# A change to a kernel

A Trainium2 kernel in Tile. Each change is traced through the code before it is run; then its result is given, and at the end why.

## The inputs

From the reference program:

~~~python
D_MODEL = 1024
BATCH = 1
SEQ = 2048
DEPTH = 1
D_INNER = D_MODEL
HEAD_DIM = 64
N_HEADS = D_INNER // HEAD_DIM
N_MIXERS = 2
GRID_W = 64
NA_ROWS = 8
NA_COLS = 16
NA_QBLOCK = 16
NA_KBLOCK = NA_QBLOCK + NA_COLS
DIL_PAIRS = ((128, 1), (512, 4), (2048, 16))
N_DIL_GROUPS = len(DIL_PAIRS)
RMS_EPS = 1e-6
NEG_INF = -1e30
kernel_name = "hybrid_natten_dilated_encoder"
_drawn_inputs = setup_inputs
def setup_inputs(seed: int = 0) -> dict:
    key = jax.random.key(seed)
    ks = jax.random.split(key, 10)
    f32 = jnp.float32
    n_in_a = 4 * D_INNER
    n_in_b = (3 * N_DIL_GROUPS + 1) * D_INNER
    return {
        "x": jax.random.normal(ks[0], (BATCH, SEQ, D_MODEL), f32),
        "norm_0": 1.0 + 0.02 * jax.random.normal(ks[1], (D_MODEL,), f32),
        "w_in_0": jax.random.normal(ks[2], (D_MODEL, n_in_a), f32) * D_MODEL ** -0.5,
        "rpb_0": 0.02 * jax.random.normal(ks[3], (N_HEADS, 2 * NA_ROWS - 1, 2 * NA_COLS - 1), f32),
        "w_out_0": jax.random.normal(ks[4], (D_INNER, D_MODEL), f32) * D_INNER ** -0.5,
        "norm_1": 1.0 + 0.02 * jax.random.normal(ks[5], (D_MODEL,), f32),
        "w_in_1": jax.random.normal(ks[6], (D_MODEL, n_in_b), f32) * D_MODEL ** -0.5,
        "w_out_1": jax.random.normal(ks[7], (D_INNER, D_MODEL), f32) * D_INNER ** -0.5,
        "norm_f": 1.0 + 0.02 * jax.random.normal(ks[8], (D_MODEL,), f32),
    }
def setup_inputs(seed=0):
    import zlib
    import numpy as np
    out = dict(_drawn_inputs(seed))
    spreads = {}
    factors = {'norm_0': 8.0, 'rpb_0': 24.106, 'norm_f': 8.985}
    for name, (base, spread) in spreads.items():
        noise = np.random.default_rng([zlib.crc32(name.encode()), seed]).standard_normal(out[name].shape)
        drawn = base * np.exp(spread * noise) if base else spread * noise
        out[name] = __import__('jax').numpy.asarray(drawn.astype(out[name].dtype))
    for name, factor in factors.items():
        out[name] = (out[name] * factor).astype(out[name].dtype)
    return out
~~~

## The kernel

This version passes the check below. Parts that the changes do not touch are left out, as marked.

~~~python
from contextlib import ExitStack
import numpy as np
import concourse.bass as bass
import concourse.tile as tile
from concourse import mybir
from concourse._compat import with_exitstack
from concourse.masks import make_identity
F32 = mybir.dt.float32
F32R = mybir.dt.float32r
BF16 = mybir.dt.bfloat16
I32 = mybir.dt.int32
AF = mybir.ActivationFunctionType
OP = mybir.AluOpType
PSUM = bass.MemoryType.PSUM
DRAM = bass.MemoryType.DRAM
S, D, H, HD = 2048, 1024, 16, 64
ROWS, GW, KH, KW = 32, 64, 8, 16
NK = D // 128
NU = 4 * D // 256
NP = H // 2
RPB_ROWS, RPB_W = 26, 32
EPS = 1e-6
ROOT = (0.703952253, 2.38924456)
ROOT_K = 2 * (2 * ROOT[0]) ** 2
# ... lines 25 to 30 stand in the diff
COL_TYPE = [0, 1, 1, 2]
TYPE_ROWS = [(0, 11), (-4, 11), (-4, 8)]
TYPE_COLS = [(0, 24), (-8, 24), (-8, 16)]
MASK_N = [[(u1 - u0) * (v1 - v0) for v0, v1 in TYPE_COLS] for u0, u1 in TYPE_ROWS]
MASK_ALL = sum(sum(n) for n in MASK_N[:2])
LAST_ALL = sum(MASK_N[2])
KINDS = {"q": 0, "k": 4, "v": 8, "g": 12}
def mask_table():
    out = []
    for t, (u0, u1) in enumerate(TYPE_ROWS):
        T = (0, 1, 3)[t]
        for c, (v0, v1) in enumerate(TYPE_COLS):
            C = (0, 1, 3)[c]
            half, qr, col, strip, kr, kc = np.ogrid[:2, T * 8:T * 8 + 8, :8, :(v1 - v0) // 8, T * 8 + u0:T * 8 + u1, :8]
            qc = C * 16 + half * 8 + col
# ... lines 46 to 49 left out
            out.append(np.where(ok, 0.0, NEG).astype(np.float32).reshape(128, -1))
    return np.concatenate(out, axis=1)
def strips(C):
    out = []
    for s in range(KEY_COLS[C][0] // 8, KEY_COLS[C][1] // 8):
        halves = [h for h in range(2) if abs(2 * C + h - s) <= 1]
        out.append((s, s - KEY_COLS[C][0] // 8, halves[0] * 64, len(halves) * 64))
    return out
@with_exitstack
def build(ctx, tc, x, xr, xt, wg, rpb, last, w_out, n0, nf, masks, out):
    nc = tc.nc
    ctx.enter_context(tc.manual_schedule())
    dram = ctx.enter_context(tc.tile_pool(name="dram", bufs=1, space=DRAM))
    qd = [dram.tile([128, S], F32, name=f"qd{p}") for p in range(NP)]
    kd = [dram.tile([128, S], F32, name=f"kd{p}") for p in range(NP)]
    sgd = [dram.tile([128, S], F32, name=f"sgd{p}") for p in range(NP)]
    vd = [dram.tile([4, S, 128], F32, name=f"vd{u}") for u in range(2)]
    ogd = [dram.tile([128, 4, NP, 128], F32, name=f"ogd{T}") for T in range(4)]
# ... lines 68 to 72 left out
    wp = pool("wp", 8)
    raw = pool("raw", 6)
    kp = pool("kp", 2)
    qp = pool("qp", 2)
    vp = pool("vp", 2)
    vhalf = []
    def vh(shape, dt, nm):
        if not vhalf:
            t = vp([128, 1024], dt, nm)
            vhalf.extend((t[:, :512], t[:, 512:]))
        return vhalf.pop(0)
    sp = pool("sp", 2)
    xp = pool("xp", 8)
    mkp = pool("mkp", 1)
    pt = pool("pt", 1)
    mp = pool("mp", 10)
    ep = pool("ep", 2)
    def sixths():
        t = pt([128, 3072], F32R, "sixths")
        return [t[:, i * 512:i * 512 + 512] for i in range(6)]
    lp = pool("lp", 1)
    ev = pool("ev", 8)
    rbp = pool("rbp", 3)
    tiny = ctx.enter_context(tc.tile_pool(name="tiny", bufs=6))
    banks = ctx.enter_context(tc.tile_pool(name="banks", bufs=8, space=PSUM))
    def bank(n, name):
        return banks.tile([128, n], F32, name=name, tag="bank")
    z = ev([128, 512], BF16, "z")
    nc.vector.memset(z, 0.0)
    zp = bank(512, "zp")
    for _ in range(8):
# ... lines 104 to 111 left out
    g0 = one.tile([128, NK], F32, name="g0")
    accs = [one.tile([128, 512], F32, name=f"acc{i}") for i in range(2)]
    nc.scalar.dma_start(g0, n0)
    def rsqrt(y, m, n):
        h = tiny.tile([128, 8], I32, name="h")[:, :n]
        a = tiny.tile([128, 8], F32, name="a")[:, :n]
        nc.vector.tensor_scalar(h, m.bitcast(I32), 1, None, op0=OP.arith_shift_right)
        nc.vector.tensor_scalar(y.bitcast(I32), h, -1, 0x5F3759DF, op0=OP.mult, op1=OP.add)
        for _ in range(3):
            nc.vector.tensor_tensor(a, y, y, OP.mult)
            nc.vector.scalar_tensor_tensor(a, a, -0.5, m, op0=OP.mult, op1=OP.mult)
            nc.vector.scalar_tensor_tensor(y, a, 1.5, y, op0=OP.add, op1=OP.mult)
    MK = []
    def load_masks():
        MK.append(mkp([128, MASK_ALL], BF16, "mk"))
# ... lines 127 to 130 left out
    woh, wol = {}, {}
    def load_item(it):
        kind, a, b = it
        t = raws[it] = raw([128, 512], F32, "raw")
        asked_at[it] = now()
        if kind == "x":
            nc.sync.dma_start(t, xt[a * 128:(a + 1) * 128, b * 512:(b + 1) * 512])
        elif kind == "w":
            nc.sync.dma_start(t, wg[a[0], :, 512 * b:512 * b + 512])
        else:
            nc.sync.dma_start(t, w_out[a * 128:(a + 1) * 128, b * 512:(b + 1) * 512])
# ... lines 142 to 209 left out
    units_two = [(k, j) for j in range(3) for k in "kqg"]
# ... lines 211 to 218 left out
    items, seen = [], set()
# ... lines 220 to 227 left out
    clock = [0.0]
    runs = [0]
    def now():
        return clock[0] + 26 * runs[0]
# ... lines 232 to 252 left out
        for _ in range(n):
# ... lines 254 to 264 left out
        while it in items[state["used"]:]:
# ... lines 266 to 273 left out
    def store(key, lag, f):
        n = len(later)
        while n and later[n - 1][0] > clock[0] + lag:
            n -= 1
        later.insert(n, (clock[0] + lag, key, f))
    def due(n):
        clock[0] += n
        while later and later[0][0] <= clock[0]:
            later.pop(0)[2]()
    written = set()
    def must(*keys):
        assert all(k in written for k in keys), keys
        for n in range(len(later) - 1, -1, -1):
            if later[n][1] in keys:
                for _ in range(n + 1):
                    later.pop(0)[2]()
                break
# ... lines 291 to 294 left out
    def give(kind, hp, c, t, bank_=False):
        while sum(e[1][0] in "kqg" for e in later) > 1:
# ... lines 297 to 299 left out
        to, at = (lambda o: lay(kind, o), of(kind, t)) if bank_ else (lambda o: o, t)
# ... lines 301 to 332 left out
        nc.scalar.activation(v, p, AF.Copy, scale=rth[:, t:t + 1] if t < 8 else 0.5)
# ... lines 334 to 336 left out
    order7 = (1, 6, 2, 7, 5, 4, 3)
    uses = {1: ("A11", "B11"), 2: ("A12", "B21"), 3: ("S4", "B22"), 4: ("A22", "T4"),
            5: ("S1", "T1"), 6: ("S2", "T2"), 7: ("S3", "T3")}
    quarter = {"A11": 0, "A12": 1, "A21": 2, "A22": 3}
    def seven_products(us, c0, X1, also):
        seq = [(n, P) for n in range(len(us)) for P in order7]
        last = len(us) - 1
        A, F, B, U = {}, {}, {}, {}
# ... lines 345 to 350 left out
        def form(n, P):
            src = A[n, uses[P][0]]
# ... lines 353 to 360 left out
        def product(n, P):
# ... lines 362 to 366 left out
            for k in range(4):
                c = slice(k * 128, k * 128 + 128)
                for m in range(3):
                    nc.tensor.matmul(B[n, P], t[:, int(m == 2), c], x[k][int(m == 1)],
                                     start=P in (1, 6, 5) and k == 0 and m == 0, stop=k == 3 and m == 2,
                                     skip_group_check=True)
# ... lines 373 to 377 left out
        def add(n, i, P):
# ... lines 379 to 401 left out
        def run():
            then = []
            for i, (n, P) in enumerate(seq):
                product(n, P)
                kind, j = us[n]
                now, then = then, []
# ... lines 408 to 434 left out
    def load_x(c0, f, k, to, cols=slice(0, 512)):
# ... lines 436 to 447 left out
    def load_v0(u, a, b, t=None, cols=slice(0, 512), by=nc.sync):
        key = u, a, b
        if key not in VR:
# ... lines 451 to 453 left out
    def split_v(u, a, b, ks=(0, 1), by=None, fresh=True):
# ... lines 455 to 485 left out
    def stage_one():
# ... lines 487 to 489 left out
        spot = mkp([128, 3, 512], F32, "spot")
        land = {f: [p([128, n], F32, "land")[:, :512] for _ in range(4)]
                for f, p, n in (("x22", xp, 512), ("x11", vh, 512))}
        land["x12"] = [kp([128, 960], F32, "land")[:, :512] for _ in range(2)] + [xp([128, 512], F32, "land") for _ in range(2)]
        sixth = sixths()
        land["x21"] = [spot[:, k] for k in range(3)] + [lp([128, 512], F32, "land")]
        slots = [(mp, 512)] * 8 + [(sp, 512)] * 2 + sixth[:2] + [(vh, 512)] * 4
# ... lines 497 to 499 left out
        def split(f, t, k, scale=None):
# ... lines 501 to 667 left out
        def t4():
# ... lines 669 to 673 left out
        def slot(*is_):
            return lambda: [ahead(i, -1) for i in is_]
        def t1(*ks):
            return lambda: [split("T1", land["x12"][k], k, "x11") for k in ks]
        v = lambda t: lambda: evac_v(1, t, ps[t])
        tile_v(4, some("T2", "x11", 0, 1, 2, 3))
        tile_v(5, v(4), t4, slot(-9), some("T3", "x22", 0, 1))
        tile_v(6, v(5), some("T3", "x22", 2, 3), slot(-8, -7))
        tile_v(7, v(6), lambda: diagonal(0), some("T4", "x21", 0), slot(-6))
        tile_v(0, v(7), lambda: spread_rstd(0), some("T4", "x21", 1), lambda: diagonal(1))
        tile_v(1, v(0), lambda: spread_rstd(1), t1(0, 1, 2))
        tile_v(2, v(1), t1(3), some("T4", "x21", 2, 3))
# ... lines 686 to 697 left out
    def stage_two():
        x12, x11, x21 = L2["x12"], L2["x11"], L2["x21"]
        x22 = [xp([128, 512], F32, "land") for _ in range(4)]
        sixth = sixths()
        for k in range(4):
            load_x(2, "x22", k, x22[k])
        slots = {"T2": [(mp, 512)] * 8,
                 "T3": [(sp, 512)] * 2 + sixth[:5] + [(lp, 512)],
                 "T4": [(vh, 512)] * 4 + [(mp, 512)] * 2 + [sixth[5], (qp, 512)]}
        def also(n, i):
            if n == 0:
                if i == 0:
                    load_ahead()
                    load_e(0, 0, xp)[0]()
                elif i == 1:
                    load_e(0, 0, xp)[1]()
                    load_masks()
                elif i == 2:
                    for f in load_e(order[1][0], 0, homes=accs):
# ... lines 717 to 726 left out
        ahead, run = seven_products(units_two, 2, X2, also)
# ... lines 728 to 734 left out
        def block(f, x, *ks):
            def g():
                if f not in X2:
                    X2[f] = [(xs([128, 512], F32R, "h"), xs([128, 512], F32R, "l")) for _ in range(4)]
                for k in ks:
# ... lines 740 to 748 left out
        def t123(*ks):
            def g():
                for k in ks:
                    a, b, c = x11[k], x12[k], x22[k]
                    nc.vector.tensor_tensor(c, c, b, OP.subtract)
                    nc.vector.tensor_tensor(b, b, a, OP.subtract)
                    nc.vector.tensor_tensor(a, a, c, OP.add)
            return g
        def t4(*ks):
            def g():
                for k in ks:
                    nc.vector.tensor_tensor(x21[k], x21[k], x11[k], OP.subtract)
            return g
        def form(f, x, *ks):
            def g():
                for k in ks:
                    h, l = (place_of(a) for a in slots[f][2 * k:2 * k + 2])
                    X2.setdefault(f, []).append((h, l))
                    split_to(h, l, x[k], None)
            return g
        def t1(*ks):
            def g():
                for k in ks:
                    split_to(*X2["B12"][k], x12[k], None)
                X2["T1"] = X2["B12"]
            return g
        pair(0, (8, 9), both(w(0, 3), lambda: spread_rstd(3)), both(lw(1, 0), block("B12", x12, 0, 1)), block("B12", x12, 2, 3),
             block("B22", x22, 0, 1))
        pair(0, (10, 11), both(v(0, 8, 9), block("B22", x22, 2, 3)), t123(0), t123(1), lw(1, 1))
        pair(0, (12, 13), v(0, 10, 11), t123(2), t123(3), both(t4(0, 1, 2, 3), lw(1, 2)))
        pair(0, (14, 15), both(v(0, 12, 13), w(1, 0)), both(w(1, 1), lw(1, 3)), w(1, 2), w(1, 3))
        pair(1, (12,), v(0, 14, 15), form("T2", x11, 0), form("T2", x11, 1))
        pair(1, (13,), both(v(1, 12), form("T2", x11, 2)), form("T2", x11, 3))
        pair(1, (14,), both(v(1, 13), form("T3", x22, 0)), form("T3", x22, 1))
        pair(1, (15,), both(v(1, 14), lambda: ahead(-9, -1)), form("T3", x22, 2), form("T3", x22, 3))
        pair(1, (8,), both(v(1, 15), lambda: ahead(-8, -1)), t1(0), t1(1), lambda: ahead(-7, -1))
        pair(1, (9,), both(v(1, 8), t1(2)), t1(3), lambda: ahead(-6, -1), form("T4", x21, 0))
        pair(1, (10,), both(v(1, 9), form("T4", x21, 1)), form("T4", x21, 2), form("T4", x21, 3))
        pair(1, (11,), both(v(1, 10), lambda: ahead(-5)), lambda: ahead(-4), both(lambda: ahead(-3), lambda: ahead(-2)),
             both(lambda: ahead(-1), v(1, 11)))
        for k in range(4):
            hh[k, 2], hl[k, 2] = X2["B11"][k]
            hh[k, 3], hl[k, 3] = X2["B12"][k]
            hh[4 + k, 2], hl[4 + k, 2] = X2["B21"][k]
            hh[4 + k, 3], hl[4 + k, 3] = X2["B22"][k]
        run()
    def projections():
        for n, (kind, j, ph, c) in enumerate(halves):
            state["half"] = n
            w = (KINDS[kind] + j, ph)
            for a in range(2):
                if n == len(halves) - 5 and a == 0:
                    for k in range(RES_EARLY):
                        load_res(*turns_[k])
                if n == len(halves) - 1:
                    if a == 0:
                        load_og(0)
                        load_og(1)
                    else:
                        store(("og0",), 9, lambda: split_og(0))
                consume(1)
                p = yield from group(w, a, c, n)
                state["event"] = clock[0]
# ... lines 812 to 818 stand in the diff
    lastp = {T: p for p, T in order}
    def slot(T, p):
        return 7 if p == lastp[T] else p - (p > lastp[T])
    def width(C):
        return KEY_COLS[C][1] - KEY_COLS[C][0]
    def load_k(p, T):
        r0, r1 = KEY_ROWS[T]
        n = (r1 - r0) * GW
        must(*[("k", p, c) for c in range(r0 // 8, (r1 + 7) // 8)])
        def keys():
            t = kp([128, 960], F32, "kt")
# ... lines 830 to 832 left out
    def load_q(p, T):
        must(("q", p, T))
        def queries():
            QT[p, T] = qp([128, 512], F32, "q")
            nc.sync.dma_start(QT[p, T], qd[p][:, T * 512:T * 512 + 512])
        return queries
    def load_v(p, T):
        r0, r1 = KEY_ROWS[T]
        must(*[("v", p // 4, t) for t in range(r0 // 2, (r1 + 1) // 2)])
# ... lines 842 to 844 left out
    def load_sg(p, T):
        must(("g", p, T))
        SG[p, T] = sp([128, 512], F32, "sgt")
        nc.sync.dma_start(SG[p, T], sgd[p][:, T * 512:T * 512 + 512])
    def load_e(p, ty, pool_=None, homes=None):
        r0, r1 = (4, 15) if ty == 0 else (0, 15)
        def rows(s):
            t = (homes[s] if homes else (pool_ or ep)([128, 512], F32, "e"))[:, :480]
# ... lines 853 to 855 left out
    def bias(p, ty, cty):
        m0 = sum(sum(n) for n in MASK_N[:ty]) + sum(MASK_N[ty][:cty])
# ... lines 858 to 860 left out
        for s in range(2):
            t = mp([128, 512], F32, "em")[:, :n]
            EM[p, ty, cty, s] = t
            (nc.gpsimd if attending[0] or not s else nc.vector).tensor_tensor(
                sh(t), E[p, s][:, u0 + 4:u1 + 4, v0 + 8:v1 + 8].rearrange("p u (s v) -> p s u v", v=8), sh(MK[0][:, m0:m0 + n]), OP.add)
    def load_last(p):
        if p % 2:
            ts = [mp([128, 512], F32, "em") for _ in range(6)]
        else:
            m = mkp([128, 1536], F32, "em")
            e = [ep([128, 512], F32, "em") for _ in range(2)]
            ts = [m[:, :288], m[:, 288:576], m[:, 576:960], m[:, 960:1344], e[0], e[1]]
        fs = []
        at = 0
        for cty, n in enumerate(MASK_N[2]):
            for s in range(2):
                EM[p, 2, cty, s] = t = ts.pop(0)[:, :n]
                fs.append(lambda t=t, a=at, n=n, s=s: nc.sync.dma_start(t, last[2 * p + s, :, a:a + n]))
            at += n
        return fs
    X, PT, O, ST = {}, {}, {}, {}
    def scores(i, between=None):
        p, T, cs = pairs[i]
# ... lines 884 to 886 left out
        for C in cs:
            c0, c1 = KEY_COLS[C]
            qs = slice(C * 128, C * 128 + 128)
            pst = [bank((r1 - r0) * (c1 - c0), f"s{s}") for s in range(2)]
            for s in range(2):
                a = slice(s * 64, s * 64 + 64)
                nc.tensor.matmul(pst[s], qt[a, qs], kt[a, :r1 - r0, c0:c1].rearrange("p r (s c) -> p s r c", c=8), start=True, stop=True)
            got.append((C, pst))
        ST[i] = st = tiny.tile([128, 12], F32, name="st")
        for j, (C, pst) in enumerate(got):
            n = (r1 - r0) * width(C)
            X[i, C] = [xp([128, 512], F32, f"x{s}")[:, :n] for s in range(2)]
            for s in range(2):
                o = 2 * j + s
                nc.vector.tensor_tensor_reduce(X[i, C][s], pst[s], EM[p, ROW_TYPE[T], COL_TYPE[C], s], -1.0, 1e38,
                                               OP.add, OP.min, st[:, o:o + 1])
            if between and j == 0:
                between()
            for s in range(2):
                o = 2 * j + s
                nc.scalar.activation(X[i, C][s], X[i, C][s], AF.Exp, bias=st[:, o:o + 1], scale=-1.0,
                                     accum_out=st[:, 4 + o:5 + o])
    def normalise(i, both=False, between=None):
        st = ST.pop(i)
        nc.vector.reciprocal(st[:, 8:12], st[:, 4:8])
        for j, C in enumerate(pairs[i][2]):
            if j and between:
                between()
            for s in range(2):
                o = 8 + 2 * j + s
                if both and j:
                    nc.scalar.activation(X[i, C][s], X[i, C][s], AF.Copy, scale=st[:, o:o + 1])
                else:
                    nc.gpsimd.tensor_scalar(X[i, C][s], X[i, C][s], st[:, o:o + 1], 1.0, op0=OP.mult, op1=OP.mult)
    def split(C):
        return [b for b in strips(C) if b[3] == 128], [b for b in strips(C) if b[3] == 64]
    def places(m):
        p, T = order[m]
        put, at = {}, [1024, 1024]
        for C in range(4):
            full, part = split(C)
            for b, blk in enumerate(full):
# ... lines 929 to 931 left out
            for blk in part:
                for s in range(2):
                    h = blk[2] // 64
                    put[C, blk[0], s, h] = at[h]
                    at[h] += 64
        return put
    def turns(m):
        p, T = order[m]
        k = 8 * (KEY_ROWS[T][1] - KEY_ROWS[T][0])
        put = places(m)
        PT[m] = t = pt([128, 3072], F32, "pta").rearrange("p (h c) -> p h c", h=2)
        banks_ = {}
        def copy(b):
            w = (512, 512, 384)[b]
            for h in range(2):
                (nc.vector.tensor_copy if h else lambda o, i_: nc.scalar.activation(o, i_, AF.Copy))(
                    t[:k, h, b * 512:b * 512 + w], banks_[b, h][:k, :w])
        for b in range(2):
            for h in range(2):
                banks_[b, h] = bank(512, f"ph{h}")
            if b == 0:
                banks_[2, 0], banks_[2, 1] = bank(384, "ph0"), bank(384, "ph1")
            lists = [[], []]
            for C in (2 * b, 2 * b + 1):
                full, part = split(C)
                for blks in (full, part):
                    for blk in blks:
                        for s in range(2):
                            for h in range(2):
                                if (C, blk[0], s, h) in put:
                                    lists[h].append((put[C, blk[0], s, h], C, s, blk[1] * k))
            for h in range(2):
                lists[h].sort()
            for n in range(max(len(l) for l in lists)):
                for h in range(2):
                    if n < len(lists[h]):
                        o, C, s, at = lists[h][n]
                        q = slice(64 * h, 64 * h + 64)
                        nc.tensor.transpose(banks_[o // 512, h][:k, o % 512:o % 512 + 64], X[2 * m + b, C][s][q, at:at + k], ident[q, q])
# ... lines 971 to 973 left out
    def values(i):
        p, T, cs = pairs[i]
        k = 8 * (KEY_ROWS[T][1] - KEY_ROWS[T][0])
        put = places(i // 2)
        if cs[0] == 0:
            O[p, T] = bank(512, "o")
# ... lines 980 to 982 left out
        for C in cs:
            X.pop((i, C))
            full, part = split(C)
            for b, (strip, _, q0, nq) in enumerate(full + part):
                for s in range(2):
                    h = slice(q0 // 64, (q0 + nq) // 64)
                    at = put[C, strip, s, h.start]
                    to = o[s * 64:s * 64 + 64, C * 128 + q0:C * 128 + q0 + nq]
                    nc.tensor.matmul(to.rearrange("d (h q) -> d h q", q=64) if nq > 64 else to,
                                     vt[:k, strip, s * 64:s * 64 + 64], t[:k, h, at:at + 64] if nq > 64 else t[:k, h.start, at:at + 64],
                                     start=b == 0, stop=b == len(full + part) - 1, skip_group_check=True)
        if cs[1] == 3:
            del VT[p, T]
            og = ev([128, 512], F32, "og")
            nc.vector.tensor_tensor(og, o, SG.pop((p, T)), OP.mult)
            def keep():
# ... lines 999 to 1011 stand in the diff
        for j in range(2):
            nc.sync.dma_start(accs[j], bass.AP(tensor=nf.tensor, offset=nf.offset + 512 * j,
                                               ap=[[0, 128], [1, 512]]))
            store(("nf", j), 36, lambda j=j: nc.scalar.activation(accs[j], accs[j], AF.Copy, scale=float(D) ** 0.5 * NF_SCALE))
# ... lines 1016 to 1035 stand in the diff
    def split_og(n):
        t = G[n]
# ... lines 1038 to 1058 stand in the diff
                nc.vector.tensor_tensor(y[:, s], ps[:, s], xr[:, s], OP.add)
            for k, s in enumerate(cut):
                to = st[:, (j if k == 0 else 5):(j if k == 0 else 5) + 1]
                nc.scalar.activation(xr[:, s], y[:, s], AF.Square, scale=0.5 ** 0.5, accum_out=to)
            if j == 0:
                nc.vector.tensor_scalar(st[:, 6:7], st[:, 0:1], 0.5 * D * EPS, None, op0=OP.add)
# ... lines 1065 to 1071 stand in the diff
            return
        nc.vector.tensor_tensor(y, ps, xr, OP.add)
        def square():
            nc.scalar.activation(xr, y, AF.Square, scale=0.5 ** 0.5, accum_out=st[:, j:j + 1])
            squared[0] += 1
        store(("y", n, j), 5, square)
    def finish(n):
        y, st = Y[n]
        h, r, a = st[:, 2:3], st[:, 3:4], st[:, 4:5]
        def root():
# ... lines 1082 to 1087 stand in the diff
            nc.vector.tensor_scalar(r.bitcast(I32), a.bitcast(I32), -1, 0x5EDFFFF9, op0=OP.mult, op1=OP.add)
            nc.vector.scalar_tensor_tensor(a, r, h, r, op0=OP.mult, op1=OP.mult)
            nc.vector.scalar_tensor_tensor(r, a, 0.5 * ROOT[1], r, op0=OP.subtract, op1=OP.mult)
            nc.vector.scalar_tensor_tensor(a, r, h, r, op0=OP.mult, op1=OP.mult)
            nc.vector.scalar_tensor_tensor(a, a, 10 / (3 * ROOT_K), a, op0=OP.subtract, op1=OP.mult)
            nc.vector.scalar_tensor_tensor(r, a, 5 / ROOT_K ** 2, r, op0=OP.add, op1=OP.mult)
        def scale():
            if n == tiles - 1:
                nc.scalar.activation(y[0], y[0], AF.Copy, scale=r)
                nc.vector.tensor_scalar(y[1], y[1], r, None, op0=OP.mult)
            else:
                for j in range(2):
                    nc.vector.scalar_tensor_tensor(y[j], y[j], r, late["nf"][j], op0=OP.mult, op1=OP.mult)
        def send():
            for j in range(2):
                (nc.scalar if n == tiles - 1 and j == 0 else nc.sync).dma_start(
                    out[n * 128:n * 128 + 128, 512 * j:512 * j + 512], y[j])
        if ended[0]:
            store(("y", n), 12, root)
            store(("y", n), 24, scale)
            store(("y", n), 44, send)
        else:
            roots.append((clock[0] + 8, n, root, scale, send))
    roots = []
    ended = [False]
    def run_roots(most=99):
        while roots and most and (roots[0][0] <= clock[0] or ended[0]):
            most -= 1
            _, n, root, scale, send = roots.pop(0)
# ... lines 1117 to 1130 stand in the diff
        if rows_due():
            split_og(n)
            ready["split"] += 1
            return True
    def outputs():
        loaded_at = late["loaded_at"] = {0: -1e9, 1: -1e9}
        def more_rows():
            load_res(*turns_[ready["res"]])
# ... lines 1139 to 1145 stand in the diff
            if ready["res"] < min(squared[0] + RES_BUFS, k + 3, len(turns_)):
# ... lines 1147 to 1153 stand in the diff
            while n >= ready["loaded"]:
                ahead(k)
# ... lines 1156 to 1163 stand in the diff
            who = {slot(n // 4, q): q for q in range(NP)}
            for i in range(NK):
                gh, gl = G[n][i]
                q = who[i]
                while (q, j) not in woh:
                    consume(1, True)
                if k < 6 and i % 2 == 0:
                    consume(1)
                nc.tensor.matmul(p, gh, woh[q, j], start=(i == 0), stop=False)
                yield 1
                nc.tensor.matmul(p, gl, woh[q, j], start=False, stop=False)
                yield 1
                nc.tensor.matmul(p, gh, wol[q, j], start=False, stop=(i == NK - 1))
                yield 1
                ahead(k, i)
            while k >= ready["res"]:
                more_rows()
            add_rows(n, j, p)
# ... lines 1182 to 1187 stand in the diff
    first = 16
    amount[0] -= first / 2
    amount[1] += first
# ... lines 1191 to 1197 stand in the diff
    alive = [True]
    def feed(n, calm=0):
        credit[0] += n
        while credit[0] > 0 or credit[0] > -calm_debt and clock[0] - state["event"] < calm:
            if alive[0]:
                got = next(fill, None)
                if got is None:
                    alive[0] = False
                    continue
            else:
                got = next(outs, None)
                if got is None:
                    due(max(credit[0], 0.0))
# ... lines 1211 to 1213 left out
            due(got)
    def later_loads(fs, lag, step):
        for k, f in enumerate(fs):
            store(("load",), lag + k * step, f)
    def all_loads():
        while any(e[1][0] == "load" for e in later):
            later.pop(0)[2]()
    def next_sums(m):
        return next((n for n in range(m + 1, cycles) if order[n][1] < 2), None)
    def begin(m):
        all_loads()
# ... lines 1225 to 1230 stand in the diff
            nx = order[m + 1]
            later_loads([load_q(*nx), load_k(*nx)], 7, 5)
            if nx[1] == 3:
                later_loads(load_last(nx[0]), 15, 1.5)
        if m == 0:
            bias(0, 0, 2)
            tables(1, 0, 1)
    def tables(m, *ctys):
        p, T = order[m]
# ... lines 1240 to 1244 left out
    attending[0] = True
    for m in range(cycles + 1):
        a = amount[m] - 8
        begin(m)
        feed(8)
        if m:
            due_here = []
            quiet[0] = True
            if a < 12 and m > 8 and m % 2:
# ... lines 1254 to 1259 stand in the diff
                run_roots(1)
            for k in range(3):
                if m == 1 and k == 2:
                    pass
                elif a > 12 or not any(due_here) and (k < 1 or k < 2 and m > 8 and m % 2 == 0):
                    got = split_rows()
                    due_here.append(got)
                    if not got:
                        consume(1, turn=True)
                    elif a < 12 and m % 2 == 0 and len(items) - state["used"] == 8:
# ... lines 1270 to 1275 stand in the diff
        feed(a * 0.4, 8 if a > 12 else 4)
        sums = next_sums(m) == m + 1
        if m:
            turns(m - 1)
            first_sums = m + 2 if m + 2 in pair_steps else m + 1 if sums and m + 1 not in pair_steps else None
            if first_sums:
                after = tiny.tile([128, 12], F32, name="st")
                nc.gpsimd.tensor_scalar(after[:88, 0:1], PT[m - 1][:88, 1, 0:1], ones[:88, 0:1], 1.0, op0=OP.mult, op1=OP.mult)
                tables(first_sums, 0, 1)
# ... lines 1285 to 1290 stand in the diff
                tables(m + 1, 2)
            if m == 0:
                feed(first)
            scores(2 * m + 1, lambda: normalise(2 * m))
            if m == 0:
                consume(2, turn=True)
        if m:
            values(2 * m - 2)
            values(2 * m - 1)
        runs[0] += 1
        for n in range(2, 24):
            if n < 8 and m == n - 2 or n == 8 and m == 5 or n in pair_steps and m == n - 3:
                for f in load_e(order[n][0], ROW_TYPE[order[n][1]], homes=accs if n >= 8 and n % 4 == 0 else None):
                    f()
        if m == 20:
            late_loads()
    ended[0] = quiet[0] = True
# ... lines 1308 to 1313 stand in the diff
    import ml_dtypes
    from concourse.bass_utils import run_bass_kernel_spmd as _run
    x = np.asarray(inputs["x"]).reshape(S, D)
    xp = x.reshape(4, 8, 8, 8, D).transpose(0, 2, 1, 3, 4).reshape(S, D)
    xc = x.reshape(ROWS, 8, 8, D).transpose(0, 2, 1, 3).reshape(S, D)
    pad = np.zeros((H, RPB_ROWS, RPB_W), np.asarray(inputs["rpb_0"]).dtype)
    pad[:, 6:6 + 2 * KH - 1, :2 * KW - 1] = np.asarray(inputs["rpb_0"])
    pad = pad.reshape(H, -1)
    spread = np.stack([pad[:, (9 - r) * RPB_W + 7 - c:][:, :480] for h in range(0, 16, 8) for r in range(8) for c in range(h, h + 8)],
# ... lines 1323 to 1325 left out
    last, at = [], MASK_ALL
    for (v0, v1), n in zip(TYPE_COLS, MASK_N[2]):
        t = spread.reshape(H, 128, 15, 32)[:, :, u0 + 4:u1 + 4, v0 + 8:v1 + 8]
        t = t.reshape(H, 128, u1 - u0, (v1 - v0) // 8, 8).transpose(0, 1, 3, 2, 4).reshape(H, 128, n)
        last.append(np.where(masks[:, at:at + n] == 0, t, np.float32(NEG)))
        at += n
    w = np.asarray(inputs["w_in_0"]).reshape(NK, 128, NU, 256).transpose(2, 1, 0, 3)
    wg = np.array([w[u] if KINDS["v"] <= u < KINDS["g"] else w[u].reshape(128, NK, 2, 128).transpose(0, 2, 1, 3).reshape(128, NK, 256)
                   for u in range(NU)]).reshape(NU, 128, 2 * D)
    arrays = {
        "x": np.ascontiguousarray(xp),
        "xr": np.ascontiguousarray(xc),
# ... lines 1338 to 1340 left out
        "last": np.ascontiguousarray(np.concatenate(last, axis=2)),
        "w_out": np.ascontiguousarray(np.asarray(inputs["w_out_0"])),
        "n0": np.ascontiguousarray(np.asarray(inputs["norm_0"]).reshape(NK, 128).T),
# ... lines 1344 to 1347 left out
    args = [nc.dram_tensor(f"in_{n}_dram", a.shape, mybir.dt.from_np(a.dtype), kind="ExternalInput").ap()
            for n, a in arrays.items()]
    args.append(nc.dram_tensor("out_0_dram", (S, D), F32, kind="ExternalOutput").ap())
    with tile.TileContext(nc) as tc:
        build(tc, *args)
    r = _run(nc, [{f"in_{n}_dram": a for n, a in arrays.items()}], core_ids=[0])
    y = r.results[0]["out_0_dram"].reshape(4, 8, 8, 8, D).transpose(0, 2, 1, 3, 4)
    return np.ascontiguousarray(y).reshape(1, S, D)
~~~

## The check

Each version is built for the chip and then run in the instruction-level simulator with its race detector on. The run must end, and the outputs must be finite and agree with the reference within bounds. A version can fail by a data race, a semaphore race, a deadlock, NaN or inf, wrong values, a read of memory that it has not written, or a refusal by the build. The simulator fills memory that was never written with NaN and refuses most reads of bytes that still belong to an earlier tile. Tile gives a tile its slot at its first write; tiles of one tag take their slots in the order in which the code first writes them, while other ready work may be reordered; a deadlock over slots is found when the kernel is built. The race detector takes semaphore waits and drains, with what follows from them, as order. Queue order serves between TensorE's matmuls and transposes, except in the row-tile case below; on another engine it does not order a compute instruction's write after an earlier compute instruction's read, whatever the distance. It also counts as data races, when nothing orders them, two engines on one PSUM bank and 32-partition quadrant, reads included; two matmuls from different row tiles of one tiling mode into one bank and quadrant; and two Pool instructions in which different Q7 cores both read or both write the same 16 partitions, the cores being counted from each operand's start partition. A wait on an engine's compute instruction covers its earlier compute instructions. Most reads of SBUF or PSUM bytes last written under another tensor's name are refused, padding included.

## Change 1, to the kernel above

~~~diff
--- before.py
+++ after.py
@@ -25,6 +25,7 @@
 NF_SCALE = -2 * ROOT[0] * 0.375 * ROOT_K ** 2
 NEG = -1e30
 RES_BUFS, RES_EARLY = 3, 1
+PLAIN = 6
 KEY_ROWS = [(0, 11), (4, 19), (12, 27), (20, 32)]
 KEY_COLS = [(0, 24), (8, 40), (24, 56), (40, 64)]
 ROW_TYPE = [0, 1, 1, 2]
@@ -812,7 +813,7 @@
                 give(kind, 2 * j + a, c, p, True)
             state["done_halves"] = n + 1
     KT, VT, QT, EM, SG, E = {}, {}, {}, {}, {}, {}
-    LAST, stored_at = {}, {}
+    stored_at = {}
     order = [(p, 0) for p in range(NP)] + [(p, T) for p in range(NP) for T in (1, 2)] + [(p, 3) for p in range(NP)]
     pairs = [(p, T, (h, h + 1)) for p, T in order for h in (0, 2)]
     N = len(pairs)
@@ -999,13 +1000,6 @@
                 nc.sync.dma_start(ogd[T][:, :, slot(T, p)], og.rearrange("p (i q) -> p i q", i=4))
                 written.add(("og", p, T))
                 stored_at[p, T] = clock[0]
-            def direct():
-                t = lp([128, 512], F32R, "last")
-                LAST[T] = h, l = t[:, :256], t[:, 256:]
-                nc.scalar.activation(h, og[:, :256], AF.Copy)
-                nc.vector.tensor_tensor(l, og[:, :256], h.bitcast(F32), OP.subtract)
-            if T == 3 and p == lastp[T]:
-                store(("last", T), 2, direct)
             store(("og", p, T), 4, keep)
     late = {}
     def late_loads():
@@ -1016,20 +1010,14 @@
         late["nf"] = accs
     RES, G, Y = {}, {}, {}
     tiles = S // 128
-    def parts(n):
-        T, i = divmod(n, 4)
-        return NK - 1 if T == 3 and i < 2 else NK
     def og_ready(n):
         T = n // 4
-        return all(("og", p, T) in written and clock[0] - stored_at[p, T] >= 12 for p in range(NP)
-                   if slot(T, p) < parts(n))
-    def whole(n):
-        return parts(n) == NK or n // 4 in LAST
+        return all(("og", p, T) in written and clock[0] - stored_at[p, T] >= 12 for p in range(NP))
     def load_og(n):
         T, i = divmod(n, 4)
-        must(*[("og", p, T) for p in range(NP) if slot(T, p) < parts(n)])
+        must(*[("og", p, T) for p in range(NP)])
         G[n] = t = wp([128, NK, 128], F32, "ograw")
-        nc.sync.dma_start(t[:, :parts(n)], ogd[T][:, i, :parts(n)])
+        nc.sync.dma_start(t, ogd[T][:, i])
     def load_res(n, j):
         RES[n, j] = rbp([128, 512], F32, "xr")
         nc.sync.dma_start(RES[n, j], x[n * 128:n * 128 + 128, 512 * j:512 * j + 512])
@@ -1038,21 +1026,18 @@
         state["event"] = clock[0]
         h, l = wp([128, NK, 128], F32R, "gh"), wp([128, NK, 128], F32R, "gl")
         for j in range(2):
-            s = slice(4 * j, min(4 * j + 4, parts(n)))
+            s = slice(4 * j, 4 * j + 4)
             nc.scalar.activation(h[:, s], t[:, s], AF.Copy)
             nc.vector.tensor_tensor(l[:, s], t[:, s], h[:, s].bitcast(F32), OP.subtract)
-        G[n] = [(h[:, i], l[:, i]) for i in range(parts(n))]
-        if parts(n) < NK:
-            q = slice(n % 4 * 128, n % 4 * 128 + 128)
-            G[n].append((LAST[n // 4][0][:, q], LAST[n // 4][1][:, q]))
+        G[n] = [(h[:, i], l[:, i]) for i in range(NK)]
     squared = [0]
     def add_rows(n, j, ps):
         xr = RES.pop((n, j))
         state["event"] = clock[0]
-        if j == 0:
-            Y[n] = [], tiny.tile([128, 8], F32, name="st3")
-        y, st = (raw if j else ev)([128, 512], F32, "y"), Y[n][1]
-        Y[n][0].append(y)
+        if n not in Y:
+            Y[n] = [None, None], tiny.tile([128, 8], F32, name="st3")
+        y, st = (raw if j and n < 3 else ev)([128, 512], F32, "y"), Y[n][1]
+        Y[n][0][j] = y
         if n == tiles - 1:
             cut = [slice(0, 256), slice(256, 512)] if j else [slice(0, 512)]
             for s in cut:
@@ -1065,7 +1050,7 @@
                 nc.scalar.activation(st[:, 7:8], st[:, 6:7], AF.Sqrt)
             else:
                 nc.vector.tensor_scalar(st[:, 7:8], st[:, 1:2], st[:, 6:7], None, op0=OP.add)
-            w = (raw if j else ev)([128, 512], F32, "yw")
+            w = ev([128, 512], F32, "yw")
             nc.vector.scalar_tensor_tensor(w, y, 0.5 ** 0.5 / NF_SCALE, late["nf"][j], op0=OP.mult, op1=OP.mult)
             Y[n][0][j] = w
             squared[0] += 1
@@ -1082,6 +1067,12 @@
             if n == tiles - 1:
                 nc.scalar.activation(h, st[:, 5:6], AF.Sqrt, bias=st[:, 7:8], scale=1.0)
                 nc.vector.reciprocal(r, h)
+                return
+            if ended[0]:
+                nc.vector.tensor_scalar(h, st[:, 0:1], st[:, 1:2], 0.5 * D * EPS, op0=OP.add, op1=OP.add)
+                nc.scalar.activation(h, h, AF.Sqrt)
+                nc.vector.reciprocal(r, h)
+                nc.vector.tensor_scalar(r, r, 0.5 ** 0.5 / NF_SCALE, None, op0=OP.mult)
                 return
             nc.vector.tensor_scalar(h, st[:, 0:1], st[:, 1:2], 0.5 * D * EPS, op0=OP.add, op1=OP.add)
             nc.vector.tensor_scalar(a.bitcast(I32), h.bitcast(I32), 1, None, op0=OP.arith_shift_right)
@@ -1117,14 +1108,14 @@
             root()
             store(("y", n), 18, scale)
             store(("y", n), 36, send)
-    turns_ = [(0, 0), (1, 0), (2, 0), (0, 1), (1, 1), (2, 1)] + [(n, j) for n in range(3, tiles) for j in range(2)]
+    turns_ = [(0, 0), (1, 0), (2, 0), (0, 1), (1, 1), (2, 1)] + [(n, j) for n in range(3, PLAIN) for j in range(2)]
     place = {}
     for k, (n, j) in enumerate(turns_):
         place.setdefault(n, k)
     ready = dict(loaded=2, split=1, res=RES_EARLY)
     def rows_due():
         n = ready["split"]
-        return (n < ready["loaded"] and "turn" in ready and place[n] <= ready["turn"] + 3 and now() - late["loaded_at"][n] >= 40 and whole(n) \
+        return (n < ready["loaded"] and "turn" in ready and place[n] <= ready["turn"] + 3 and now() - late["loaded_at"][n] >= 40 \
                 and sum(1 if hasattr(g, "rearrange") else 2 for g in G.values()) <= 6)
     def split_rows():
         n = ready["split"]
@@ -1139,7 +1130,7 @@
             ready["res"] += 1
         def ahead(k, i=0):
             n = ready["loaded"]
-            if n < tiles and place[n] <= k + 4 and og_ready(n):
+            if n < PLAIN and place[n] <= k + 4 and og_ready(n):
                 load_og(n)
                 loaded_at[n] = now()
                 ready["loaded"] += 1
@@ -1147,7 +1138,7 @@
                 more_rows()
             n = ready["split"]
             ready["turn"] = k
-            if ended[0] and n < ready["loaded"] and place[n] <= k + 2 and now() - loaded_at[n] >= 28 and whole(n):
+            if ended[0] and n < ready["loaded"] and place[n] <= k + 2 and now() - loaded_at[n] >= 28:
                 split_og(n)
                 ready["split"] += 1
         for k, (n, j) in enumerate(turns_):
@@ -1156,8 +1147,6 @@
                 if n >= ready["loaded"]:
                     yield None
             while n >= ready["split"]:
-                while not whole(ready["split"]):
-                    yield None
                 split_og(ready["split"])
                 ready["split"] += 1
             p = bank(512, "po")
@@ -1182,6 +1171,145 @@
             if j == 1:
                 del G[n]
                 finish(n)
+    PAIRS = [(n, n + 1) for n in range(PLAIN, tiles - 2, 2)] + [(tiles - 1, tiles - 2)]
+    A, F, B, U, R, T4 = {}, {}, {}, {}, {}, {}
+    quarters = {"B11": (0, 0), "B12": (0, 1), "B21": (1, 0), "B22": (1, 1)}
+    def load_quarter(f, k, to):
+        r, c = quarters[f]
+        R[f, k] = to
+        nc.sync.dma_start(to, w_out[(4 * r + k) * 128:(4 * r + k + 1) * 128, c * 512:c * 512 + 512])
+    def land_first():
+        homes = [xp([128, 512], F32, "land") for i in range(3)] + [mp([128, 512], F32, "land") for _ in range(4)]
+        homes.append(kp([128, 960], F32, "land")[:, :512])
+        which = [(f, k) for k in range(2) for f in ("B22", "B12", "B11")] + [("B22", 2), ("B12", 2)]
+        return [lambda w=w, h=h: load_quarter(*w, h) for w, h in zip(which, homes)]
+    def land_rest():
+        homes = [mp([128, 512], F32, "land") for _ in range(6)] + [kp([128, 960], F32, "land")[:, :512], sp([128, 512], F32, "land")]
+        which = [("B11", 2)] + [(f, 3) for f in ("B22", "B12", "B11")] + [("B21", k) for k in range(4)]
+        for w, h in zip(which, homes):
+            load_quarter(*w, h)
+    def sums_of(f, ks):
+        for k in ks:
+            if f == "T3":
+                nc.gpsimd.tensor_tensor(R["B22", k], R["B22", k], R["B12", k], OP.subtract)
+            elif f == "T1":
+                nc.vector.tensor_tensor(R["B12", k], R["B12", k], R["B11", k], OP.subtract)
+            elif f == "T2":
+                R["T2", k] = qp([128, 512], F32, "t2") if k == 3 else lp([128, 512], F32, "t2") if k == 0 else vh([128, 512], F32, "t2")
+                nc.gpsimd.tensor_tensor(R["T2", k], R["B11", k], R["B22", k], OP.add)
+            else:
+                nc.vector.tensor_tensor(R["B21", k], R["B21", k], R["T2", k], OP.subtract)
+    TF = {}
+    plain_of = {"B11": (0, 0), "B21": (1, 0), "B22": (1, 1)}
+    def split_quarter(f, ks, homes):
+        src = {"T1": "B12", "T2": "T2", "T3": "B22", "T4": "B21"}[f]
+        for k in ks:
+            t, h = R[src, k], homes.pop(0)
+            l = t.bitcast(F32R)
+            nc.scalar.activation(h, t, AF.Copy)
+            nc.vector.tensor_tensor(l, t, h.bitcast(F32), OP.subtract)
+            TF.setdefault(f, []).append((h, l))
+    def load_rows_of(m, f):
+        n, half = PAIRS[m][int(f[1]) - 1], int(f[2]) - 1
+        T, i = divmod(n, 4)
+        must(*[("og", p, T) for p in range(NP) if slot(T, p) // 4 == half])
+        A[m, f] = raw([128, 512], F32, "raw")
+        nc.sync.dma_start(A[m, f].rearrange("p (k q) -> p k q", k=4), ogd[T][:, i, 4 * half:4 * half + 4])
+    def form_rows(m, P):
+        src = A[m, uses[P][0]]
+        F[m, P] = t = wp([128, 2, 512], F32R, "f")
+        nc.scalar.activation(t[:, 0], src, AF.Copy)
+        nc.vector.tensor_tensor(t[:, 1], src, t[:, 0].bitcast(F32), OP.subtract)
+    def sum_rows(m, f):
+        a, b, o = {"S1": ("A21", "A22", OP.add), "S2": ("S1", "A11", OP.subtract),
+                   "S3": ("A11", "A21", OP.subtract), "S4": ("A12", "S2", OP.subtract)}[f]
+        A[m, f] = xp([128, 512], F32, "s") if f in ("S1", "S2") else A[m, {"S3": "A21", "S4": "A12"}[f]]
+        nc.gpsimd.tensor_tensor(A[m, f], A[m, a], A[m, b], o)
+    def load_rest_of(m, j, k):
+        n = PAIRS[m][j]
+        RES[n, k] = (qp if (j, k) == (1, 0) else rbp)([128, 512], F32, "xr")
+        nc.sync.dma_start(RES[n, k], x[n * 128:n * 128 + 128, 512 * k:512 * k + 512])
+    def rows_product(m, P):
+        n0, n1 = PAIRS[m]
+        if P in (1, 6, 5):
+            B[m, P] = bank(512, "py")
+            for Q in {1: (2,), 6: (7, 4), 5: (3,)}[P]:
+                B[m, Q] = B[m, P]
+        t = F.pop((m, P))
+        f = uses[P][1]
+        for k in range(4):
+            c = slice(k * 128, k * 128 + 128)
+            xh, xl = TF[f][k]
+            for i, (a, b) in enumerate(((0, xh), (0, xl), (1, xh))):
+                nc.tensor.matmul(B[m, P], t[:, a, c], b, start=P in (1, 6, 5) and k == 0 and i == 0, stop=k == 3 and i == 2,
+                                 skip_group_check=True)
+                due(1)
+        if P == 1:
+            U[m, 1] = ep([128, 512], F32, "p1")
+            nc.scalar.activation(U[m, 1], B[m, 1], AF.Copy)
+        elif P == 2:
+            add_rows(n0, 0, B[m, 2])
+        elif P in (6, 7):
+            U[m, P] = xp([128, 512], F32, "u")
+            nc.vector.tensor_tensor(U[m, P], B[m, P], U[m, 1], OP.add)
+            to = (n0, 1) if P == 6 else (n1, 1)
+            r = RES.pop(to)
+            nc.gpsimd.tensor_tensor(U[m, P], U[m, P], r, OP.add)
+            RES[to] = U[m, P]
+            if P == 7:
+                r = RES.pop((n1, 0))
+                nc.gpsimd.tensor_tensor(U[m, 1], U[m, 1], r, OP.add)
+                RES[n1, 0] = U[m, 1]
+        elif P == 5:
+            add_rows(n1, 1, B[m, 5])
+        elif P == 4:
+            add_rows(n1, 0, B[m, 4])
+            finish(n1)
+        else:
+            add_rows(n0, 1, B[m, 3])
+            finish(n0)
+    def rows_by_seven():
+        for f, (r, c) in plain_of.items():
+            TF[f] = [(woh[4 * r + k, c], wol[4 * r + k, c]) for k in range(4)]
+        seq = [(0, 1), (1, 1), (0, 2), (1, 2)] + [(m, P) for m in (0, 1) for P in order7 if P not in (1, 2)]
+        seq += [(m, P) for m in range(2, len(PAIRS)) for P in order7]
+        at = {s: i for i, s in enumerate(seq)}
+        todo = {}
+        def on(i, f, *a):
+            todo.setdefault(i, []).append((f, a))
+        for i, s in enumerate(seq):
+            if i >= 4:
+                on(i - 3, form_rows, *s)
+        for m in range(len(PAIRS)):
+            s = at[m, 6] if m < 2 else at[m, 1]
+            first = s - (5 if m == 1 else 7)
+            if m:
+                if m == 1:
+                    names = ((first, "A21"), (first, "A22"))
+                else:
+                    names = ((first, "A21"), (first, "A22"), (first + 2, "A11"), (first + 3, "A12"))
+                for i, f in names:
+                    on(i, load_rows_of, m, f)
+                for i, f in ((2, "S1"), (2, "S2"), (2, "S3"), (3, "S4")) if m == 1 else ((4, "S1"), (4, "S2"), (5, "S3"), (7, "S4")):
+                    on(first + i, sum_rows, m, f)
+            for d, j, k in ((-2, 0, 1), (-2, 0, 0), (-1, 1, 1), (0, 1, 0)):
+                if m > 1:
+                    on(s + d, load_rest_of, m, j, k)
+                elif (j, k) != (0, 0) and (m, j, k) != (0, 0, 1):
+                    on(s + d, load_rest_of, m, j, k)
+        for f in ("S1", "S2", "S3", "S4"):
+            sum_rows(0, f)
+        for i, (m, P) in enumerate(seq):
+            rows_product(m, P)
+            if i == 0:
+                split_quarter("T1", range(4), [wol[k, 1] for k in range(4)])
+            if i == 1:
+                t = pt([128, 3072], F32R, "t4")
+                split_quarter("T4", range(4), [t[:, k * 512:k * 512 + 512] for k in range(4)])
+            for d in sorted(todo):
+                if d <= i:
+                    for f, a in sorted(todo.pop(d), key=lambda e: e[0] is form_rows):
+                        f(*a)
     cycles = len(order)
     dense, end_of_it = 16.5, 24
     amount = [dense] * 25
@@ -1191,7 +1319,7 @@
     for m in range(8, 24):
         amount[m] += 1.5 if m % 2 == 0 else -1.5
     calm_debt = 3
-    amount += [(96 * (12 - len(units_two)) + 546 - sum(amount) - first - end_of_it) / (cycles - 25)] * (cycles - 25) + [end_of_it]
+    amount += [(96 * (12 - len(units_two)) + 48 * PLAIN - sum(amount) - first - end_of_it) / (cycles - 25)] * (cycles - 25) + [end_of_it]
     fill = projections()
     outs = outputs()
     credit = [0.0]
@@ -1225,6 +1353,12 @@
         quiet[0] = False
         if m >= 1:
             later_loads([lambda: load_sg(*order[m - 1])], 1, 0)
+        if m == cycles - 1:
+            later_loads(land_first(), 1, 1)
+        if m == cycles:
+            later_loads([land_rest], 4, 0)
+            later_loads([lambda f=f, i=i: load_rows_of(i, f) for f in ("A11", "A12") for i in range(2)], 6, 0.5)
+            later_loads([lambda f=f: load_rows_of(0, f) for f in ("A21", "A22")], 10, 0.5)
         if m < cycles:
             later_loads([lambda: load_v(*order[m])], 4, 0)
         if m + 1 < cycles:
@@ -1254,6 +1388,9 @@
                 normalise(2 * m - 1, True, lambda: due_here.append(split_rows() or consume(1, turn=True)))
             else:
                 normalise(2 * m - 1, True)
+            if m == cycles:
+                sums_of("T3", range(4))
+                sums_of("T2", range(4))
             if a > 12:
                 run_roots()
             elif not rows_due():
@@ -1270,6 +1407,8 @@
                         feed(a * 0.2)
                         consume(1, turn=True)
                 feed(a * 0.2)
+            if m == cycles:
+                sums_of("T1", (0, 1))
         else:
             feed(a * 0.6)
         quiet[0] = False
@@ -1285,6 +1424,8 @@
         if m == cycles:
             all_loads()
             feed(6)
+            for s in ((0, 1), (1, 1), (0, 2), (1, 2)):
+                form_rows(*s)
         else:
             scores(2 * m)
             if sums:
@@ -1308,6 +1449,14 @@
     store(("roots",), 8, run_roots)
     while next(outs, 0) != 0:
         due(1)
+    for e in ((0, 0, 0), (1, 0, 0), (0, 0, 1)):
+        load_rest_of(*e)
+    sums_of("T1", (2, 3))
+    for ks in ((0, 1), (2, 3)):
+        sums_of("T4", ks)
+        split_quarter("T2", ks, [R["B11", k].bitcast(F32R) for k in ks])
+    split_quarter("T3", range(4), [woh[k, 1] for k in range(4)])
+    rows_by_seven()
     due(1e9)
 def kernel(**inputs):
     import concourse.bacc as _bacc
~~~

### Trace

**Step 1. The hunks, in order.**
- `PLAIN = 6` is new. The `LAST` dict, `direct`, `parts` and `whole` go, and with them one `lp` tile per use. `load_og` now reads all eight slots of `ogd`.
- `add_rows`: `Y[n][0]` becomes a two-entry list. `y` and `w` move from `raw` to `ev`, except where `j and n < 3`.
- `finish`: a Sqrt and reciprocal branch runs once `ended[0]` is set.
- `turns_`, `ahead` and `rows_due` stop at tile 6.
- New block: tiles 6 to 15 in five pairs by seven products. It touches `xp`, `mp`, `kp`, `sp`, `qp`, `lp`, `vh`, `raw`, `wp`, `ep`, `rbp`, `pt` and three banks per pair.
- `amount`: 546 becomes `48 * PLAIN`.
- `begin`: `land_first` at `m == cycles - 1`; `land_rest` and row loads at `m == cycles`.
- Main loop: `sums_of` and four `form_rows` at `m == cycles`. The tail drains `outs`, splits, then calls `rows_by_seven`.

**Step 2. Algebra.** T3 = B22-B12 is made in place. T2 = B11+T3, T1 = B12-B11 and T4 = B21-T2. The bank of P1 gains P2, which gives C11. The bank of P6 gains P7 and P4. `U[m,1]` is P1, so P1+P6+P7+P4 is C21, because T4 has its sign turned. The bank of P5 gives C22 with `U[m,7]`. After P3 it gives C12 with `U[m,6]`. `start` is set for P in (1, 6, 5) only, one group per bank. All seven agree.

**Step 3. Scale in `finish`.** h = 0.5·D·(mean square + eps). The factor `0.5 ** 0.5 / NF_SCALE` undoes both the half and the NF_SCALE in `late["nf"]`. Tile 15 is n0 of pair (15, 14), so j=0 (P2) comes before j=1 (P3), as its branch needs. Closed.

**Step 4. Can `slot` permute K?** `lastp` is 7 for every T, so slot(T,p) = p. `4 * half:4 * half + 4` then matches w_out rows 4r+k. `must` asserts that the key is already in `written`. Pairs 0 and 1 need T=1 and T=2, stored at cycle 23 or earlier. T=3 is first needed in `rows_by_seven`, after `outs` has drained. Closed.

**Step 5. Weights overwritten.** T1 takes `wol[k,1]` and T3 takes `woh[k,1]`, k<4. Those are the halves of B12, which no product uses. Both splits follow the draining of `outs`. T2's high part lands on B11, and `sums_of("T1", (2, 3))` comes before it. Closed.

**Step 6. Do the row loads fit `raw` (6)?** At cycle 32 there are A11 and A12 of two pairs, then A21 and A22 of pair 0: six. In `seq`, at[1,6]=9 and first=4. At i=4, pair 0's A11 and A21 are dead, since the form of (0,7) is at i=2. A12, A22, two of pair 1 and two new ones make six. For pair 2, first=7 and at most five are live; pair 3 with first=14 also has five. Fits.

**Step 7. Are sums made before forms?** Pair 1: S1, S2 and S3 at i=6, and the form of (1,6) at i=6 is sorted last. Pair 2: the form of A12 is at 13 and S4 at 14. In order.

**Step 8. `wp` (8).** Four F tiles are formed at cycle 32. With h and l of tiles 4 and 5 that makes eight. Nine would need a late split of tile 5. The hidden lines of `feed` decide how far `outs` has run, so this stays open but minor.

**Step 9. Where do the landing tiles of cycle 31 live?** `land_first` runs from `begin(31)` with lag 1, so its DMAs are written during `feed(8)`, ahead of `turns(30)`, `scores(62)` and `scores(63)`.
- `mp` (10): p=7 is odd, so `load_last` holds six; four more make ten. Exact fit.
- `kp` (2): K of cycle 31 plus one landing tile. Fits.
- `xp` (8): `homes = [xp([128, 512], F32, "land") for i in range(3)]`.

Each `scores(i)` makes `X[i, C] = [xp([128, 512], F32, f"x{s}")[:, :n] for s in range(2)]` for two values of C, so four tiles. A cycle calls it twice, so eight tiles, which is all of `xp`. The helper's lines are left out. The use of `xp` with one count for several names reads as one shared set of eight, as do the exact fits above.

**Step 10. Lifetimes in `xp` at cycle 31.** At the landing, X[60] and X[61] hold all eight slots. Their last readers are the transposes in `turns(30)`, written later. The three DMAs can wait for those, if nothing needed there is queued behind them on sync. After `turns(30)` the land tiles, first in the tag, hold three slots.

They hold B22, B12 and B11 for k=0. `split_quarter` keeps them as the low part of T3, the low part of T1 and the high part of T2, and products read them up to the last pair. They are not released at any point in the attention.

X[62] takes four more: 3+4 = 7. The first reduce of `scores(63)` takes the eighth. The second reduce, still at j=0, needs a ninth.

**Step 11. Can anything free a ninth slot?** Only X[62] could go. Its last readers are the transposes of `turns(31)`, in cycle 32. They read tiles scaled by `normalise(62)`, which is called through `between()` after both j=0 reduces. Its `nc.vector.reciprocal(st[:, 8:12], st[:, 4:8])` follows the blocked reduce on VectorE, and `tc.manual_schedule()` makes that engine issue in the order written.

So the reduce waits for the release of X[62], that waits for the transposes, they wait for the scaled X[62], and this waits for the reciprocal behind the reduce. The cycle is closed. The second half of `scores(63)` would need eleven slots in all, and the releases stand after it.

**Step 12. Remaining places.** `land_rest` takes six `mp` at cycle 32, after `em` is dead: ten with the first four. T2 takes `qp`, `lp` and `vh` tiles, all free of attention data by then or soon after. S1, S2 and `u` would be further `xp` users beside the three land tiles, with five slots left. None is met before cycle 31.

**Step 13. Weighing.** The arithmetic, row loads and weight reuse close. The three landing tiles in `xp` overfill a tag that `scores` fills exactly, on every schedule, and the slot search at build meets this before any value exists. The open point in `wp` ranks below it. The forecast is a deadlock over slots.

Verdict before the run: it deadlocks (chance of passing: 4 in 100).

### Result

The version deadlocked.

~~~text
DeadlockException: Deadlock detected!
Tile x1_10857 (needed by I-10859, InstCustomDveAnt from kernel.py::902) is waiting for a slot of tag 'xp' of pool 'xp' (bufs=8); all of that tag's slots are held by land_10714, land_10715, land_10716, x0_10835, x0_10841, x0_10856, x1_10836, x1_10842.
If the tiles on a line above must be live at the same time, raise bufs= for their tag or give some of them another tag.
  line 1500, in kernel: with tile.TileContext(nc) as tc:
~~~

## Trying a fix

Steps 9 to 11 found this: `land_10714` to `land_10716` keep three of the eight `xp` slots, the listed `x0` and `x1` tiles the other five, and `x1_10857` is the ninth. The landings need a home outside `xp`; `mkp`, with 1536 free columns after cycle 30, supplies all three.

~~~diff
--- before.py
+++ after.py
@@ -1180,5 +1180,6 @@
         nc.sync.dma_start(to, w_out[(4 * r + k) * 128:(4 * r + k + 1) * 128, c * 512:c * 512 + 512])
     def land_first():
-        homes = [xp([128, 512], F32, "land") for i in range(3)] + [mp([128, 512], F32, "land") for _ in range(4)]
+        wide = mkp([128, 1536], F32, "land")
+        homes = [wide[:, i * 512:i * 512 + 512] for i in range(3)] + [mp([128, 512], F32, "land") for _ in range(4)]
         homes.append(kp([128, 960], F32, "land")[:, :512])
         which = [(f, k) for k in range(2) for f in ("B22", "B12", "B11")] + [("B22", 2), ("B12", 2)]
~~~

`xp` again holds only the eight score tiles through cycle 31. The one `mkp` slot last held `em` for p=6, read by `scores(60)` and `scores(61)`; p=7 uses `mp`, and no later printed line asks for `mkp`. Three 512-column slices fill its 1536 columns exactly. The build stopped at the first deadlock, so the open `wp` count in cycle 32, `ev`, and orders in the seven products remain the main risks. Chance of passing: 77 in 100.

The patched version was refused by the build.

~~~text
DOES NOT COMPILE: [INTERNAL_ERROR] [NCC_INLA001] Unhandled exception with message: === BIR verification failed ===
Reason: Instruction output is consumed by FP32r matmult I-11212 but is not rounded to FP32r
Instruction: I-10723
Opcode: DMACopy
Instruction Source: (DMACopy: I-10723)Source Kernel "kernel:"File "kernel.py",line 1180
Output index: 0
Argument AP:
Access Pattern: [[1536,128],[1,512]]
Offset: 0
Memory Location: {land_10714}@SB<0,158976>(128x6144)#Internal DebugInfo: <land_10714||[128, 1536]>
[cut]
~~~

### A second try, on top of the first

The slot deadlock is gone: the build now passes it and shows a fault behind it. DMA I-10723 writes F32 into columns 0 to 511 of `land_10714`, the 1536-column tile, and FP32r matmul I-11212 consumes that tile. `split_quarter` lays its low part over the F32 source with `l = t.bitcast(F32R)`, and the T2 high part goes over B11 likewise. The rounding does come later, but the build still counts the unrounded write. Whether whole-tile overwrites would pass is not shown; slices of `kp` and `vh` run the same risk. So all 16 lows and 4 T2 highs need tiles written only as F32R. Room exists: `mp` 10, `vh` 4, `kp` 2, `xp` 2, `sp` 1, `lp` 1, taken as sources die. Dead B11 tiles start the chain in `mp`.

~~~diff
--- before.py
+++ after.py
@@ -1203,9 +1203,10 @@
     TF = {}
     plain_of = {"B11": (0, 0), "B21": (1, 0), "B22": (1, 1)}
-    def split_quarter(f, ks, homes):
+    def part(pool_, n=512):
+        return pool_([128, n], F32R, "part")[:, :512]
+    def split_quarter(f, ks, homes, lows):
         src = {"T1": "B12", "T2": "T2", "T3": "B22", "T4": "B21"}[f]
         for k in ks:
-            t, h = R[src, k], homes.pop(0)
-            l = t.bitcast(F32R)
+            t, h, l = R[src, k], homes.pop(0), lows.pop(0)
             nc.scalar.activation(h, t, AF.Copy)
             nc.vector.tensor_tensor(l, t, h.bitcast(F32), OP.subtract)
@@ -1304,8 +1305,10 @@
             rows_product(m, P)
             if i == 0:
-                split_quarter("T1", range(4), [wol[k, 1] for k in range(4)])
+                split_quarter("T1", range(4), [wol[k, 1] for k in range(4)],
+                              [part(mp), part(xp), part(mp), part(kp, 960)])
             if i == 1:
                 t = pt([128, 3072], F32R, "t4")
-                split_quarter("T4", range(4), [t[:, k * 512:k * 512 + 512] for k in range(4)])
+                split_quarter("T4", range(4), [t[:, k * 512:k * 512 + 512] for k in range(4)],
+                              [part(mp), part(mp), part(mp), part(kp, 960)])
             for d in sorted(todo):
                 if d <= i:
@@ -1456,6 +1459,9 @@
     for ks in ((0, 1), (2, 3)):
         sums_of("T4", ks)
-        split_quarter("T2", ks, [R["B11", k].bitcast(F32R) for k in ks])
-    split_quarter("T3", range(4), [woh[k, 1] for k in range(4)])
+        if ks[0] == 0:
+            split_quarter("T2", ks, [part(vh), part(sp)], [part(vh), part(lp)])
+        else:
+            split_quarter("T2", ks, [part(mp), part(mp)], [part(xp), part(vh)])
+    split_quarter("T3", range(4), [woh[k, 1] for k in range(4)], [part(vh), part(mp), part(mp), part(mp)])
     rows_by_seven()
     due(1e9)
~~~

No FP32r operand of the split quarters now shares a tile with an F32 write. `mp` ends with ten new tiles, each first written after a landing tile has had its last read; `kp` swaps both slots. `xp` keeps two parts and leaves six for S and `u`. Risks are a left-out use of `vh` or `sp`, a release that comes later than counted, and values or a race in the seven products, which have not yet run. Chance of passing: 66 in 100.

The patched version passed the check.

The pass confirms that the landing tiles fit outside `xp` and that the build accepts lows and T2 highs in tiles written only as F32R; the patched version was not run on a chip. It cures both faults and gives up in-place reuse of the landing tiles and of the T2 sums. "So all 16 lows and 4 T2 highs need" such tiles goes further than the runs: moving whole-tile or `kp` and `vh` overwrites was not tested alone.

## Why change 1 failed

Two rules decide the case. A tag must hold the peak of its live tiles, by the check's slot rules: three tiles kept to the last pair and the eight of two `scores` calls make 11 for 8 slots. Before the change those eight were the only `xp` tiles live there.

The second rule comes from the build's refusal in the first try, whose message names a DMACopy, here from `w_out`: the output of such a DMA into a tile that an FP32r matmul consumes has to be rounded to FP32r when it is written. The change lays F32R results over tiles first filled in F32 by DMA, and the build refused this in the sliced `mkp` tile. A rounding that follows in place did not satisfy it there. The patch puts the results that lay over F32 data into new tiles written only as F32R; two of them may be halves of one `vp` tile. The F32 landing tiles only feed the sums and splits.

On a chip. The build stops while the instructions are being ordered, so no program exists and nothing reaches a chip.

The trace in hindsight. The forecast was right, and steps 9 to 11 decided it. Step 4 has one false number: "stored at cycle 23 or earlier". `order[23]` is (7, 2), and `values(46)` and `values(47)` run at m = 24, with `keep` stored 4 later, so the cycle is 24 at the earliest. Its conclusion stands, as the loads come at cycle 32. Step 9 read the left-out pool helper as one shared tag, which the message confirms. The `wp` doubt of step 8, which rested on the left-out lines of `feed`, is settled for the patched version, which passed. Step 5 asked whether the bytes were free to overwrite, but not whether the build accepts an F32 tile as the home of an F32R operand; the first try brought that fault to light.

To carry over. Where such a tile is to become an FP32r operand, check also which writes that tile itself receives; an earlier F32 tile in the same slot did not stop the patched version.
